# A change to a kernel

A Trainium2 kernel in raw Bass. Each change is traced through the code before it is run; then its result is given, and at the end why.

## The inputs

From the reference program:

~~~python
D_MODEL = 1024
BATCH = 1
SEQ = 256
DEPTH = 2
N_META = 16
N_A_LAYERS = DEPTH // 2
N_B_LAYERS = DEPTH - N_A_LAYERS
CONV_W = 3
N_HEADS = 8
QK_NOPE_DIM = 128
QK_ROPE_DIM = 64
V_DIM = 128
Q_RANK = 384
KV_RANK = 256
ROPE_THETA = 10000.0
Q_BLOCK = 128
N_GROUPS = 8
EXPERTS_PER_GROUP = 8
N_EXPERTS = N_GROUPS * EXPERTS_PER_GROUP
TOP_K_IN_GROUP = 2
D_EXPERT = 256
EXPERT_BLOCK = 128
NORM_EPS = 1e-6
MIX_WIDTH = 2 * D_MODEL
HEAD_DIM = 128
HGRN_WIDTH = MIX_WIDTH // 2
NSA_WIDTH = MIX_WIDTH - HGRN_WIDTH
HGRN_HEADS = HGRN_WIDTH // HEAD_DIM
NSA_HEADS = NSA_WIDTH // HEAD_DIM
NSA_KV_GROUPS = 2
NSA_HEADS_PER_GROUP = NSA_HEADS // NSA_KV_GROUPS
KV_WIDTH = NSA_KV_GROUPS * HEAD_DIM
N_BRANCHES = 3
HGRN_CHUNK = 64
CMP_BLOCK = 32
CMP_STRIDE = 16
SEL_BLOCK = 64
N_SELECT = 16
WINDOW = 512
ROPE_THETA_2 = 500000.0
ROT_DIM = HEAD_DIM // 4
FORCE_SCORE = 1e4
IN_COLS = sum(IN_SPLITS)
_drawn_inputs = setup_inputs
def setup_inputs(seed=0):
    out = dict(first_inputs(seed))
    for name, value in second_inputs(seed + 1).items():
        if name != "x":
            out[name + "_2"] = value
    return out
def setup_inputs(seed=0):
    import zlib
    import numpy as np
    out = dict(_drawn_inputs(seed))
    spreads = {}
    factors = {'kv_norm_g': 6.676,
     'ckv_norm_g': 6.503,
     'cq_norm_g': 8.0,
     'cmp_pos_k_2': 8.0,
     'cmp_b1_k_2': 64.0,
     'cmp_b1_v_2': 8.0}
    for name, (base, spread) in spreads.items():
        noise = np.random.default_rng([zlib.crc32(name.encode()), seed]).standard_normal(out[name].shape)
        drawn = base * np.exp(spread * noise) if base else spread * noise
        out[name] = __import__('jax').numpy.asarray(drawn.astype(out[name].dtype))
    for name, factor in factors.items():
        out[name] = (out[name] * factor).astype(out[name].dtype)
    return out
~~~

## The kernel

This version passes the check below. Parts that the changes do not touch are left out, as marked.

~~~python
from contextlib import ExitStack
import concourse.bass as bass
from concourse import mybir
F32 = mybir.dt.float32
BF16 = mybir.dt.bfloat16
F32R = mybir.dt.float32r
I32 = mybir.dt.int32
U32 = mybir.dt.uint32
ALU = mybir.AluOpType
ACT = mybir.ActivationFunctionType
AX = mybir.AxisListType.X
P = 128
D = 1024
DC = D // P
META = 16
SEQ = 256
T = META + SEQ
TT = 3
TP = TT * P
HEADS = 8
# ... lines 21 to 31 left out
MLA_SCALE = 192.0 ** -0.5
NSA_SCALE = 128.0 ** -0.5
# ... lines 34 to 44 left out
F_F, F_Q, F_NQ, F_KS, F_KW, F_KC, F_VC, F_HZ, F_NZ = 0, 8, 16, 24, 26, 28, 30, 32, 40
SPLITS = dict(hq=1024, hf=1024, hi=1024, hz=1024, nq=1024, kc=256, vc=256, ks=256, vs=256, kw=256, vw=256, ng=24, nz=1024)
def units_2():
# ... lines 48 to 52 left out
    for name, kind, to in (("hf", "f", F_F), ("hq", "f", F_Q), ("hi", "v", 0), ("kc", "f", F_KC), ("vc", "f", F_VC),
# ... lines 54 to 97 left out
VEC = dict(mix0=8, mix1=8, ffn0=8, ffn1=8, convw=24, kvg=8, ckvg=2, cqg=3, fing=8,
# ... lines 99 to 112 left out
        self.eng, self.seen = eng, {}
    def next(self, sem, k=1):
        self.seen[sem.name] = self.seen.get(sem.name, 0) + k
        self.eng.wait_ge(sem, self.seen[sem.name])
class Chain(Turns):
    def __init__(self, eng, sem):
        super().__init__(eng)
        self.sem = sem
    def link(self, ins, sem=None):
        sem = sem or self.sem
        ins.then_inc(sem, 1)
        self.next(sem)
def build(nc, h_in, consts_in, vecs_in, dense, experts, out):
    with ExitStack() as ctx:
        def sb(name, shape, dt=F32):
            return ctx.enter_context(nc.sbuf_tensor(name, shape, dt))
        def sem(name):
            return ctx.enter_context(nc.semaphore(name))
        def sb_both(name, shape, split=None):
            with nc.sbuf_tensor(name + "_parts", split or shape, F32R) as parts:
                pass
            return sb(name, shape), parts
        ring, ring_parts = sb_both("ring", [P, RING, UNIT])
        consts = sb("consts", [P, CONST_N])
        vecs, vecs_parts = sb_both("vecs", [P, VEC_N])
        hT = sb("hT", [P, DC, T])
        x2_flat = sb("x2", [P, DC * T])
        x2 = x2_flat[:, 0:DC * SEQ].rearrange("p (c t) -> p c t", c=DC)
# ... lines 141 to 146 stand in the diff
        wng_hi = sb("wng_hi", [P, VEC["wng0"]], F32R)
        n_last = sb("n_last", [P, 2], I32)
        arena, arena_parts = sb_both("arena", [P, ARENA], [P, (DC + 48 + 12) * SEQ])
        psum = ctx.enter_context(nc.psum_tensor("banks", [P, 8, 512], F32))
        flat = psum[:, :, :].rearrange("p b n -> p (b n)")
        def C(name):
            a, n = CONST_AT[name]
            return consts[:, a:a + n]
        def V(name, of=vecs):
            a, n = VEC_AT[name]
            return of[:, a:a + n]
        class Place:
            def __init__(self, at=0, of=None):
                self.at, self.of = at, arena if of is None else of
            def __call__(self, *shape):
                n = 1
                for k in shape:
                    n *= k
                v = self.of[:, self.at:self.at + n]
                self.at += n
                assert self.at <= ARENA, self.at
                if len(shape) == 2:
                    v = v.rearrange("p (a b) -> p a b", a=shape[0])
                if len(shape) == 3:
                    v = v.rearrange("p (a b c) -> p a b c", a=shape[0], b=shape[1])
                return v
        small_set = sem("small_set")
        eps_set, tokens_in, const_in, late_in = (sem(n) for n in ("eps_set", "tokens_in", "const_in", "late_in"))
        landed = [sem(f"landed{s}") for s in range(PAIRS_OF_SLOTS)]
        w_hi, w_ready = sem("w_hi"), sem("w_ready")
        x_hi, x_lo = sem("x_hi"), sem("x_lo")
        nrm_sq, nrm_sum, nrm_root, nrm_out = (sem(n) for n in ("nrm_sq", "nrm_sum", "nrm_root", "nrm_out"))
        dve_chain, act_chain = sem("dve_chain"), sem("act_chain")
# ... lines 180 to 188 left out
        b2 = {n: sem(f"b2_{n}") for n in (
# ... lines 190 to 192 left out
            "wo_done wo_copied x_new g_hi n_new n_hi n_lo oh_hi oh_lo on_hi on_lo").split()}
# ... lines 194 to 197 left out
        cv_yt, cv_yh, cv_n, cv_nh = a(DC, T), a(DC, T), a(DC, T), a(DC, T)
# ... lines 199 to 203 left out
        cv_ns, cv_ys = [x_upper, x_lower], [y_hi, y_lo]
# ... lines 205 to 215 left out
        ml_kv, ml_q = a(DC, T), a(DC, T)
        ml_kn, ml_qn = ml_kv, ml_q
# ... lines 218 to 220 left out
        ml_ckvn, _, ml_cqn, _ = a(2, T), a(2, T), a(3, T), a(3, T)
# ... lines 222 to 227 left out
        ml_ckv, ml_cq, ml_sq = a(2, T), a(3, T), a(5, T)
# ... lines 229 to 240 left out
        ml_os, ml_kvs, ml_qs, ml_ckvs, ml_cqs = [o_hi, o_lo], [kv_hi, kv_lo], [q_hi, q_lo], [c_hi, c_lo], [d_hi, d_lo]
        a = Place()
        b_at_0 = a.at
        b_n, b_p, b_v = a(DC, SEQ), a(48, SEQ), a(6, 2, SEQ)
# ... lines 245 to 250 left out
        b_d = hT[:, :, :].rearrange("p c t -> p (c t)")[:, 0:HEADS * SEQ]
        c1_parts = [x[:, HEADS * SEQ:HEADS * SEQ + P] for x in (hT[:, :, :].rearrange("p c t -> p (c t)"), x2_flat)]
# ... lines 253 to 259 left out
        b_ns = [p_parts[:, F_F:F_F + DC, :], n_parts]
# ... lines 261 to 277 left out
        def _(sp):
            sp.dma_start(wide(hT[:, :, :]), h_in).then_inc(tokens_in, 16)
            first_c, first_v = CONST_AT["iota"][0], VEC_AT["kvg"][0]
# ... lines 281 to 294 left out
            def experts_first(layer, units):
                for u in units:
# ... lines 297 to 339 left out
            for c in range(0, DC, 2):
                sp.wait_ge(b2["x_new"], 2 * DC + c + 2)
                sp.dma_start(out[:, c * SEQ:(c + 2) * SEQ], wide(x2[:, c:c + 2, :])).then_inc(stored, 16)
            sp.wait_ge(stored, 16 * DC // 2)
        @block.tensor
        def _(pe):
# ... lines 346 to 366 left out
            def norm_sum(sq, n, w, bank):
                for c in range(n):
                    t.next(nrm_sq)
                    m = mm(psum[:, bank, 0:w], C("ones"), sq[:, c, :], c, n)
                m.then_inc(nrm_sum, 1)
            def split(n):
                for _ in range(n):
                    t.next(x_lo)
                    yield
            def logits(layer, k):
# ... lines 377 to 379 left out
                wr = V(f"wr{layer}").rearrange("p (k n) -> p k n", k=8)
# ... lines 381 to 412 left out
            def conv():
# ... lines 414 to 416 left out
                for j in range(4):
                    for part in range(3):
                        w = unit(8, 256)
                        for half in range(2):
                            if j and part == 0:
                                pe.wait_ge(cv_y, 2 * (j - 1) + half + 1)
                            for k in range(8):
                                next(ready, None)
                                m = mm3(psum[:, 3 * half + part, 0:T], both(w, k, slice(half * P, half * P + P)), both(cv_ns, k, every), k, 8)
# ... lines 426 to 490 left out
            def mla():
# ... lines 492 to 494 left out
                for c in range(2):
                    for k in range(8):
                        next(ready, None)
                        m = mm3(psum[:, c, 0:T], both(w, k, slice(c * P, c * P + P)), both(ml_kvs, k, every), k, 8)
# ... lines 499 to 501 left out
                for c in range(2):
                    for k in range(8):
                        if c:
                            next(ready, None)
                        m = mm3(psum[:, 2 + c, 0:T], both(w, k, slice(c * P, c * P + P)), both((ml_kvs, ml_qs)[c], k, every), k, 8)
# ... lines 507 to 509 left out
                for c in range(2):
                    for k in range(8):
                        m = mm3(psum[:, 4 + c, 0:T], both(w, k, slice(c * P, c * P + P)), both(ml_qs, k, every), k, 8)
# ... lines 513 to 524 left out
                for h in range(HEADS):
                    b = tile()
                    for k in range(2):
                        next(ready, None)
                        m = mm3(psum[:, b, 0:T], both(w, k, slice(h * P, h * P + P)), both(ml_ckvs, k, every), k, 2)
# ... lines 530 to 532 left out
                for i in range(TT):
                    n = min(P, T - i * P)
                    for half in range(2):
                        b = tile()
                        for k in range(2):
                            m = mm3(psum[0:n, b, :], both(ml_ckvs, k, slice(i * P, i * P + n)), both(w, k, slice(half * 512, half * 512 + 512)), k, 2)
# ... lines 539 to 541 left out
                for h in range(HEADS // 2):
                    b = tile()
                    for k in range(3):
                        next(ready, None)
                        m = mm3(psum[:, b, 0:T], both(w, k, slice(h * P, h * P + P)), both(ml_cqs, k, every), k, 3)
                    m.then_inc(ml["pj_done"], 1)
                heads = [(h, 5) for h in range(5)] + [(h, 3) for h in range(3)]
                def queries(h, n=4):
# ... lines 550 to 554 left out
                    for k in range(3):
                        m = mm3(psum[:, b, 0:T], both(w, k, slice(at * P, at * P + P)), both(ml_cqs, k, every), k, 3)
# ... lines 557 to 607 left out
            def layer2(layer):
# ... lines 609 to 613 left out
                def normed_2(k):
                    if fresh[k]:
                        t.next(b2["n_lo"])
                        fresh[k] = False
                def bank(only=None):
# ... lines 619 to 627 left out
                def tile(u, half, only=None):
# ... lines 629 to 631 left out
                    o = psum[:, bank(only), 0:SEQ]
                    cut = slice(half * P, half * P + P)
                    for k in range(8):
                        normed_2(k)
                        if UNITS_2[u][0] == "v":
                            m = mm3(o, both(b_ns, k, cut), both(w, k, every), k, 8)
                        else:
                            m = mm3(o, both(w, k, cut), both(b_ns, k, every), k, 8)
                    m.then_inc(b2["pj_done"], 1)
                def make(what, n):
# ... lines 642 to 645 left out
                    if what == "rot":
                        pe.wait_ge(b2["pj_copied"], first_tile + MADE["unit", n])
                        src = b_p[0:32, UNITS_2[n][1]:UNITS_2[n][1] + 2, :]
                        m = mm(psum[0:32, bank(), :], C("rotn")[0:32, :], wide(src), 0, 1)
                    if what == "c1":
                        b = bank()
# ... lines 652 to 659 left out
                    if what == "c1sum":
                        o = psum[:, bank(), 0:2 * NCMP]
# ... lines 662 to 664 left out
                    if what == "c2":
                        o = psum[:, bank(), :]
                        t.next(b2["c1_ready"])
                        if n == 0:
                            m = mm(o[:, 0:2 * NCMP], V(f"w2k{layer}"), wide(n_c1[0]), 0, 1)
                        else:
                            for g in range(2):
                                m = mm(o[0:NCMP, g * P:g * P + P], n_c1[1][:, g, :], V(f"w2v{layer}"), 0, 1)
                    if what == "crot":
                        o = psum[0:32, bank(), 0:2 * NCMP]
# ... lines 675 to 679 left out
                wng = [x.rearrange("p (k n) -> p k n", k=8) for x in (wng_hi[:, :], V(f"wng{layer}", vecs_parts))]
                for i in range(2):
                    for k in range(8):
                        m = mm3(psum[:, 4, i * 24:i * 24 + 24], both(b_ns, k, slice(i * P, i * P + P)), both(wng, k, every), k, 8)
# ... lines 684 to 782 left out
                    mm(o, b_v[:, 4, 0, cut], pt[:, 0, 0:SEQ], 0, 6)
                    mm(o, b_v[:, 5, 0, cut], pt[:, 1, 0:SEQ], 1, 6)
                    mm(o[:, P:SEQ], b_v[:, 4, 1, cut], pt[:, 0, SEQ:SEQ + P], 2, 6)
                    mm(o[:, P:SEQ], b_v[:, 5, 1, cut], pt[:, 1, SEQ:SEQ + P], 3, 6)
                    for i in range(2):
                        m = mm(o[:, i * P:i * P + P], n_vc[0:NCMP, g, :], pt[0:NCMP, i, 3 * P:4 * P], 4 + i, 6)
                    m.then_inc(b2["pv_done"], 1)
                for u in range(2, 4):
                    if u == 3:
                        t.next(b2["o_n"], HEADS)
                        pe.wait_ge(b2["pj_copied"], n_tile)
                    part_out(u, 0, 0, 2 * u)
                    part_out(u, 1, 0, 2 * u + 1)
                for u in range(4):
                    part_out(u, 0, 1, 2 * u)
                    part_out(u, 1, 1, 2 * u + 1)
                pe.wait_ge(b2["wo_copied"], DC * layer + 1)
                norm_sum(b_qe, DC, SEQ, 0)
            conv()
            moe(0)
            mla()
            moe(1)
            norm_sum(squares[:, :, 0:SEQ], DC, SEQ, 0)
            layer2(0)
            layer2(1)
        @block.scalar
        def _(act):
            t = Chain(act, act_chain)
# ... lines 811 to 819 stand in the diff
            def upper(last):
                while to_split and to_split[0] <= last:
                    n = to_split.pop(0)
                    slot = n % PAIRS_OF_SLOTS
                    act.wait_ge(landed[slot], 16 * (n // PAIRS_OF_SLOTS + 1))
                    copy(ring_parts[:, PAIRS_OF_SLOTS + slot, :], ring[:, slot, :]).then_inc(w_hi, 1)
            def upper_chunk(parts, whole, c):
                copy(parts[0][:, c, :], whole[:, c, :]).then_inc(x_hi, 1)
            def conv():
                t.next(tokens_in, 16)
                for c in range(DC):
                    square(squares[:, c, :], hT[:, c, :])
                upper(0)
                t.next(eps_set)
                norm_root(D, T, 7)
                upper(1)
                for c in range(DC):
                    t.next(nrm_out)
                    upper_chunk(cv_ns, cv_n, c)
                for j in range(4):
                    upper(3 * j + 3)
                    for half in range(2):
                        act.wait_ge(cv_pe, 6 * j + 3 + half)
                        copy(cv_csb[:, half, :], psum[:, 3 * half + 1, 0:T]).then_inc(cv_c, 1)
                    upper(3 * j + 4)
                    for half in range(2 if j else 0):
                        t.next(cv_y)
                        upper_chunk(cv_ys, cv_yt, 2 * j - 2 + half)
# ... lines 848 to 850 left out
            def moe(layer):
                s = moe_sem[layer]
                after = (CONV_UNITS, FIRST_2)[layer]
                for c in range(DC):
                    upper(min(after - 2 + c // 2, after - 1))
                    t.next(pr_add)
                    square(squares[:, c, :], hT[:, c, :])
                act.wait_ge(route["lg_done"], layer + 1)
                for rows, at, n in ((P, 0, TT - 1), (T - (TT - 1) * P, TT - 1, 1)):
                    m = act.activation(r_t[0:rows, at:at + n], psum[0:rows, 0, TT * 72 + at:TT * 72 + at + n], ACT.Sqrt,
                                       scale=1.0 / D, bias=eps[0:rows, :])
                m.then_inc(route["r_root"], 1)
                for n in range(2):
                    act.wait_ge(route["dg_ready"], 2 * layer + n + 1)
                    act.activation(wide(r8[2 + 4 * n]), wide(r8[1 + 4 * n]), ACT.Exp).then_inc(route["exp_done"], 1)
                act.wait_ge(route["xr_done"], layer + 1)
                for i in range(TT):
                    m = act.activation(mo_row[:, i, :], flat[:, 512 + i * D:512 + i * D + D], ACT.Copy, scale=r_t[:, i:i + 1])
# ... lines 869 to 883 left out
                for c in range(DC):
                    act.wait_ge(s["add_done"], n * DC + (c + 2))
                    if layer:
                        square(squares[:, c, 0:SEQ], hT[:, c, META:T])
                    else:
                        square(squares[:, c, :], hT[:, c, :])
            def mla():
# ... lines 891 to 893 left out
                for parts, whole in ((ml_kvs, ml_kv), (ml_qs, ml_q)):
                    for c in range(DC):
                        t.next(nrm_out)
                        upper_chunk(parts, whole, c)
# ... lines 898 to 900 left out
                for i in range(2):
                    copy(ml_ckv[:, i, :], psum[:, i, 0:T])
# ... lines 903 to 906 left out
                copy(ml_cq[:, 2, :], psum[:, 3, 0:T]).then_inc(ml["a_copied"], 1)
                norm_root(256, T, 7)
                for c in range(2):
                    t.next(nrm_out)
                    upper_chunk(ml_ckvs, ml_ckvn, c)
# ... lines 912 to 914 left out
                for i in range(2):
                    copy(ml_cq[:, i, :], psum[:, 4 + i, 0:T])
                    square(ml_sq[:, 2 + i, :], psum[:, 4 + i, 0:T])
                square(ml_sq[:, 4, :], ml_cq[:, 2, :])
# ... lines 919 to 932 left out
                def exps(h):
                    _, least, total = ml_st[h % 2]
                    t.next(ml["mx_ready"])
                    for i in range(TT):
                        n, keys = min(P, T - i * P), min(T, i * P + P)
                        b, at, to_ = 2 * (h % 2) + i // 2, (0, P, 0)[i], (0, P, 3 * P)[i]
                        m = act.activation(ml_e[h % 2][0:n, to_:to_ + keys], psum[0:n, b, at:at + keys], ACT.Exp,
                                           scale=MLA_SCALE, bias=least[0:n, i:i + 1], accum_out=total[0:n, i:i + 1])
                    m.then_inc(ml["e_done"], 1)
                for k in range(21):
                    if k == HEADS:
                        norm_root(384, T, 7)
                        for c in range(3):
                            t.next(nrm_out)
                            upper_chunk(ml_cqs, ml_cqn, c)
# ... lines 948 to 964 left out
            def land(what, n, layer, halves=(0, 1), only=None):
# ... lines 966 to 968 left out
                for half in halves if what == "unit" else (0,):
# ... lines 970 to 984 left out
                    if what == "c1sum":
                        act.activation(wide(n_c1[n]), psum[:, b, 0:2 * NCMP], ACT.Identity, bias=V(f"b1{'kv'[n]}{layer}"))\
# ... lines 987 to 990 left out
                        act.activation(wide(n_ce), wide(n_c1[n]), ACT.Exp, scale=-1.0).then_inc(b2["c1_exp"], 1)
# ... lines 992 to 1000 left out
            def layer2(layer):
                for c in range(DC):
                    t.next(b2["x_new"])
                    square(b_qe[:, c, :], x2[:, c, :])
                norm_root(D, SEQ, 7)
                for c in range(DC):
                    t.next(b2["n_new"])
                    copy(b_ns[0][:, c, :], b_n[:, c, :]).then_inc(b2["n_hi"], 1)
                if layer == 0:
                    t.next(b2["lb_d"])
                    act.activation(wide(b_lbt), wide(b_lbt), ACT.Exp).then_inc(b2["lb_e"], 1)
# ... lines 1012 to 1017 left out
                act.activation(wide(b_k), f, ACT.Sigmoid, scale=-1.0).then_inc(b2["sig_done"], 1)
# ... lines 1019 to 1023 left out
                act.activation(wide(b_g), wide(b_g), ACT.Ln).then_inc(b2["ln_done"], 1)
# ... lines 1025 to 1027 left out
                for job in range(9):
                    if job < 8:
                        for x in half_d:
                            t.next(b2["lv_d"])
                            act.activation(x, x, ACT.Exp).then_inc(b2["lv_e"], 1)
# ... lines 1033 to 1035 left out
                def gate(units):
                    act.wait_ge(b2["pj_copied"], n_tile)
                    for _, u in units:
                        x = wide(b_p[:, UNITS_2[u][1]:UNITS_2[u][1] + 2, :])
                        act.activation(x, x, ACT.Silu).then_inc(b2["z_ready"], 1)
                def exps(h):
                    _, least, total = n_st[h % 2]
                    t.next(b2["mx_ready"])
                    for br in range(2):
                        for i, at, n in ((0, 0, P), (1, P, SEQ)):
                            c = 2 * br + i
                            m = act.activation(n_e[h % 2][:, br, at:at + n], psum[:, 2 * (h % 2) + br, at:at + n], ACT.Exp,
                                               scale=NSA_SCALE, bias=least[:, c:c + 1], accum_out=total[:, c:c + 1])
# ... lines 1049 to 1051 left out
                act.activation(wide(n_cs), wide(n_cs), ACT.Exp).then_inc(b2["ce_done"], 1)
# ... lines 1053 to 1059 left out
                t.link(act.activation(wide(b_qe), flat[:, 2048:4096], ACT.Ln, scale=1.0 / P, bias=eps[:, :]))
                act.activation(wide(b_qe), wide(b_qe), ACT.Exp, scale=-0.5).then_inc(b2["oroot"], 1)
# ... lines 1062 to 1092 left out
            conv()
            moe(0)
            mla()
            moe(1)
            upper(FIRST_2)
            norm_root(D, SEQ, 0)
            upper(FIRST_2 + 1)
            layer2(0)
            layer2(1)
        @block.gpsimd
        def _(gp):
            t = Turns(gp)
            n_unit = 0
            def lower(lo, whole, hi):
                return gp.tensor_tensor(lo, whole, hi, ALU.subtract)
            def split_unit():
                nonlocal n_unit
                slot, n_unit = n_unit % PAIRS_OF_SLOTS, n_unit + 1
                t.next(w_hi)
                lower(ring_parts[:, slot, :], ring[:, slot, :], ring_parts[:, PAIRS_OF_SLOTS + slot, :])\
                    .then_inc(w_ready, 1)
            def layer2(layer):
                nonlocal n_unit
                if layer:
                    gp.wait_ge(b2["ng_done"], layer)
                else:
                    t.next(b2["x_new"])
                gates, hi = V(f"wng{layer}"), wng_hi[:, :]
# ... lines 1121 to 1137 stand in the diff
                        at = slice(2 * HGRN_AT[h], 2 * HGRN_AT[h] + 2)
                        lower(b_ohs[1][:, at, :], b_p[:, F_HZ + at.start:F_HZ + at.stop, :], b_ohs[0][:, at, :])\
                            .then_inc(b2["oh_lo"], 1)
                    split_unit()
                    t.next(b2["on_hi"])
                    lower(b_ons[1][:, h, :], b_p[:, F_NZ + h, :], b_ons[0][:, h, :]).then_inc(b2["on_lo"], 1)
                for _ in range(4):
                    split_unit()
            def split_chunks(parts, whole, chunks, done=None):
                for c in chunks:
                    t.next(done or x_hi)
                    lower(parts[1][:, c, :], whole[:, c, :], parts[0][:, c, :]).then_inc(x_lo, 1)
# ... lines 1150 to 1177 stand in the diff
            layer2(0)
            layer2(1)
# ... lines 1180 to 1191 stand in the diff
            def ts(o, a, s1, op1, s2=None, op2=None, sem=None):
                t.link(v.tensor_scalar(o, a, s1, s2, op1, op2) if op2 else v.tensor_scalar(o, a, s1, None, op1), sem)
            def stt(o, a, s, b, op1, op2, sem=None):
                t.link(v.scalar_tensor_tensor(o, a, s, b, op1, op2), sem)
            def red(o, a, op, sem=None):
                t.link(v.tensor_reduce(o, a, AX, op), sem)
            def rep(a, n):
                return a.unsqueeze(len(a.shape)).to_broadcast([*a.shape, n])
            def rep_mid(a, n):
                return a.unsqueeze(1).to_broadcast([a.shape[0], n, a.shape[1]])
            def residual(layer):
                s = moe_sem[layer]
                gain = V(f"ffn{layer}")
                for c in range(DC):
                    t.next(pr_done)
                    if c == 0:
                        v.memset(mo_n[:, :, T:TP], 0.0)
                        v.memset(r_t, 1.0)
                    if c == 1:
                        v.memset(mo_sw[:, :], 0.0).then_inc(s["sw_ready"], 1)
                        v.memset(mo_stw, 0.0).then_inc(s["stw_done"], 1)
                    if c == 2:
                        v.memset(mo_y[:, 0:512], 0.0).then_inc(s["ya_ready"], 1)
                        v.memset(mo_y[:, 512:1024], 0.0).then_inc(s["yd_ready"], 1)
                    tt(hT[:, c, :], hT[:, c, :], psum[:, 6 + c % 2, 0:T], ALU.add, pr_add)
                    v.tensor_scalar(mo_n[:, c, 0:T], hT[:, c, :], gain[:, c:c + 1], None, ALU.mult).then_inc(route["x_gain"], 1)
            def conv():
                t.link(v.memset(eps[:, :], EPS), eps_set)
# ... lines 1220 to 1226 stand in the diff
                        c = 2 * j + half
                        t.next(cv_c)
                        v.wait_ge(cv_pe, 6 * j + 5 + half)
                        tt(cv_z[:, 2:T + 2], cv_csb[:, half, :], psum[:, 3 * half + 2, 0:T], ALU.mult)
                        ts(cv_t, cv_z[:, 0:T], cw[:, 0, c:c + 1], ALU.mult)
                        for k in range(1, 3):
                            stt(cv_t, cv_z[:, k:T + k], cw[:, k, c:c + 1], cv_t, ALU.mult, ALU.add)
                        tt(cv_yt[:, c, :], cv_t, psum[:, 3 * half, 0:T], ALU.mult, cv_y)
                residual(0)
            def moe(layer):
                s = moe_sem[layer]
                if layer == 0:
                    t.next(late_in, 48)
                v.wait_ge(route["lg_done"], layer + 1)
                v.wait_ge(route["r_root"], layer + 1)
                t.link(v.reciprocal(r_t, r_t), route["r_ready"])
                lg = mo_lg
                tt(lg, psum[:, 0, 0:TT * 72].rearrange("p (t n) -> p t n", t=TT), rep(r_t, 72), ALU.mult)
                revidx = rep_mid(C("revidx"), TT)
                def first(oh, x, i):
                    stt(r8[9], x, 0.0, revidx, ALU.is_equal, ALU.mult)
                    red(r1[i], r8[9], ALU.max)
                    tt(oh, r8[9], rep(r1[i], 8), ALU.is_equal)
                gmax, gsum, pg = r1[0], r1[1], r1[2]
                red(gmax, lg[:, :, 0:8], ALU.max)
                tt(r8[1], lg[:, :, 0:8], rep(gmax, 8), ALU.subtract, route["dg_ready"])
                grp = r8[3]
                first(grp, r8[1], 9)
# ... lines 1255 to 1258 left out
                tt(r8[5], r8[4], rep(r1[3], 8), ALU.subtract, route["dg_ready"])
# ... lines 1260 to 1265 left out
                tt(r8[0], prob, rep(r1[6], 8), ALU.subtract)
# ... lines 1267 to 1275 left out
                t.link(v.reciprocal(pg, r1[7]))
# ... lines 1277 to 1289 left out
                def add(i, c):
                    v.wait_ge(s["cmb_done"], i * DC + c + 1)
                    v.tensor_tensor(hT[:, c, :], hT[:, c, :], psum[:, 6 + c % 2, 0:T], ALU.add).then_inc(s["add_done"], 1)
# ... lines 1293 to 1298 left out
                t.link(v.tensor_copy(n_last[:, layer:layer + 1], r_c))
                t.link(v.tensor_copy(n_iter[:, layer:layer + 1], r_n), route["iter_ready"])
                v.wait_ge(route["iter_ready"], layer + 1)
                n = v.value_load(n_iter[0:1, layer:layer + 1], min_val=QUADS, max_val=QUADS * ROUNDS)
                with v.Fori(0, n) as i:
                    v.wait_ge(s["st_ready"], i + 1)
                    v.wait_ge(s["stw_done"], i + 1)
                    v.tensor_tensor(mo_stw, mo_st, rep(mo_w[:, :, bass.ds((i % QUADS) * 4, 4)], SLOT), ALU.mult)\
                     .then_inc(s["stw_ready"], 1)
                    v.wait_ge(s["prep_done"], i + 1)
                    v.wait_ge(s["stw_ready"], i + 1)
                    slots(((i + 1) % QUADS) * 4, ((i + 1) // QUADS) * SLOT)
                    v.wait_ge(s["silu_done"], i + 1)
                    v.tensor_tensor(mo_h, mo_silu, psum[:, 3, 256:512], ALU.mult).then_inc(s["h_ready"], 1)
                    v.wait_ge(s["ht_done"], i + 1)
                    v.tensor_copy(wide(mo_ht), psum[:, 3, 0:256]).then_inc(s["ht_ready"], 1)
                    v.wait_ge(s["add_done"], i * DC + 1)
                    for c in range(DC):
                        add(i, c)
                    v.wait_ge(s["used"], i * QU + QU)
                    v.tensor_copy(mo_y[:, 512:1024], psum[:, 5, :]).then_inc(s["yd_ready"], 1)
                v.wait_ge(s["add_done"], n * DC + 1)
                for c in range(DC):
                    add(n, c)
                v.wait_ge(s["add_done"], n * DC + (DC + 1))
            def rope(x, rot, cos, sin, tmp, sem=None):
                tt(tmp, rot, sin, ALU.mult)
                tt(x, x, cos, ALU.mult)
                tt(x, x, tmp, ALU.add, sem)
            def mla():
                for st in ml_st:
# ... lines 1330 to 1342 stand in the diff
                    mx, least, _ = ml_st[h % 2]
                    t.next(ml["sc_done"])
                    for i in range(TT):
                        n, keys = min(P, T - i * P), min(T, i * P + P)
                        b, at = 2 * (h % 2) + i // 2, (0, P, 0)[i]
# ... lines 1348 to 1356 stand in the diff
                    for i in range(TT):
# ... lines 1358 to 1363 stand in the diff
            def bounds():
                lg = V("lbl").rearrange("p (l c) -> p l c", l=2)
                tt(b_bl, lg[:, 0], lg[:, 1], ALU.max)
                tt(b_lbt, lg, rep_mid(b_bl, 2), ALU.subtract, b2["lb_d"])
                t.next(b2["lb_e"])
                tt(b_bl, b_lbt[:, 0], b_lbt[:, 1], ALU.add)
                t.link(v.reciprocal(b_bl, b_bl))
                tt(b_lbt, b_lbt, rep_mid(b_bl, 2), ALU.mult)
                tt(b_lb[:, 0], b_lbt[:, 0], b_lbt[:, 0], ALU.subtract)
                tt(b_lb[:, 1], b_lbt[:, 0], b_lbt[:, 1], ALU.add)
                tt(b_lb[:, 1], b_lb[:, 1], b_lbt[:, 0], ALU.subtract)
                ts(b_lb, b_lb, 0.0, ALU.max)
                ts(b_lbi, b_lb, -1.0, ALU.mult, 1.0, ALU.add)
            def layer2(layer):
# ... lines 1378 to 1384 stand in the diff
                t.next(b2["sig_done"])
                tt(b_g, b_g, rep(b_lbi[:, layer], SEQ), ALU.mult)
                tt(b_g, b_g, rep(b_lb[:, layer], SEQ), ALU.add)
                ts(b_g, b_g, LN_LEAST, ALU.max, sem=b2["lin_ready"])
                tt(b_k, b_k, rep(b_lbi[:, layer], SEQ), ALU.mult)
                t.next(b2["ln_done"])
                for h in range(HEADS):
                    m = v.tensor_tensor_scan(b_b[:, h, :], C("reset"), b_g[:, h, :], 0.0, ALU.mult, ALU.add)
                t.link(m)
                q = b_p[:, F_Q:F_Q + HEADS, :]
                landed_by("unit", 7)
                masks = C("lev").rearrange("p (j t) -> p j t", j=7).bitcast(U32)
                def decay(job, part):
                    b, d = wide(b_b[:, 4 * part:4 * part + 4, :]), b_d[:, part * D:part * D + D]
                    if job < len(LEVELS):
                        n = LEVELS[job]
                        x, o = (y.rearrange("p (k n) -> p k n", n=n) for y in (b, d))
                        ref = x[:, :, n // 2 - 1:n // 2].to_broadcast([P, D // n, n // 2])
                        v.tensor_tensor(o[:, :, 0:n // 2], ref, x[:, :, 0:n // 2], ALU.subtract)
                        tt(o[:, :, n // 2:n], x[:, :, n // 2:n], ref, ALU.subtract, b2["lv_d"])
                        return
                    end = CHUNK - 1
                    if job == 6:
                        x, o = (y.rearrange("p (k c n) -> p k c n", c=2, n=CHUNK) for y in (b, d))
                        v.tensor_tensor(o[:, :, 0], x[:, :, 0, end:].to_broadcast([P, PAIRS // 2, CHUNK]), x[:, :, 0], ALU.subtract)
                        t.link(v.tensor_copy(o[:, :, 1], x[:, :, 1]), b2["lv_d"])
                        return
                    x, o = (y.rearrange("p (h c n) -> p h c n", c=4, n=CHUNK) for y in (b, d))
                    tt(b_bl[:, 0:4], x[:, :, 0, end], x[:, :, 1, end], ALU.add)
                    v.tensor_tensor(o[:, :, 0], rep(b_bl[:, 0:4], CHUNK), x[:, :, 0], ALU.subtract)
                    v.tensor_tensor(o[:, :, 1], x[:, :, 1, end:].to_broadcast([P, 4, CHUNK]), x[:, :, 1], ALU.subtract)
                    v.tensor_copy(o[:, :, 2], x[:, :, 2])
                    tt(o[:, :, 3], x[:, :, 3], x[:, :, 2, end:].to_broadcast([P, 4, CHUNK]), ALU.add, b2["lv_d"])
                def gather(job):
                    for part in range(2):
                        t.next(b2["lv_mm"])
                        if job == 7:
                            at = 2048 + part * 4 * P
                            t.link(v.tensor_copy(wide(b_ax[:, 4 * part:4 * part + 4, :]), flat[:, at:at + 4 * P]), b2["lv_at"])
# ... lines 1424 to 1426 left out
                        t.link(v.copy_predicated(b_at[:, 8 * part:8 * part + 8, :], rep_mid(mask, 8),
# ... lines 1428 to 1432 left out
                def positions(kv):
                    landed_by("unit", (U_KC, U_VC)[kv])
                    x = b_p[:, (F_KC, F_VC)[kv]:(F_KC, F_VC)[kv] + 2, :]
                    pos = V(f"pos{'kv'[kv]}{layer}").rearrange("p (l o) -> p l o", l=2)
# ... lines 1437 to 1440 left out
                    t.link(m, b2["kp_ready"])
                for job in range(9):
# ... lines 1443 to 1447 left out
                    for what, n in JOBS[job - 1] if job else []:
                        if what == "rot":
                            rope_unit(n)
                        if what == "c1sum":
                            t.next(b2["c1_exp"])
                            ts(n_ce, n_ce, 1.0, ALU.add)
                            t.link(v.reciprocal(n_ce, n_ce))
# ... lines 1455 to 1471 left out
                def maxima(h):
                    mx, least, _ = n_st[h % 2]
                    t.next(b2["sc_done"])
                    for br in range(2):
                        for i, at, n in ((0, 0, P), (1, P, SEQ)):
                            c = 2 * br + i
                            m = v.tensor_reduce(mx[:, c:c + 1], psum[:, 2 * (h % 2) + br, at:at + n], AX, ALU.max)
                    t.link(m)
                    ts(least, mx, -NSA_SCALE, ALU.mult, sem=b2["mx_ready"])
# ... lines 1481 to 1487 left out
                t.link(m)
                maxima(0)
                red(n_cmx, each, ALU.max)
                tt(each, each, rep(n_cmx, NCMP), ALU.subtract, b2["cs_ready"])
# ... lines 1492 to 1494 left out
                t.link(m)
                red(n_csum, each, ALU.add)
                ts(n_csum, n_csum, 1e-30, ALU.max)
                t.link(v.reciprocal(n_csum, n_csum))
# ... lines 1499 to 1503 left out
                maxima(1)
                def gated(u):
                    v.wait_ge(b2["z_ready"], 8 * layer + (BEFORE_HEADS + IN_HEADS).index(("unit", u)) + 1)
                def output(h):
                    t.next(b2["pv_done"])
                    tile = b_p[:, F_NZ + h, :]
                    gated(U_NZ + h // 2)
                    tt(tile, tile, psum[:, 6, 0:SEQ], ALU.mult, b2["o_n"])
                for h in range(HEADS):
                    e, (_, _, total), pt = n_e[h % 2], n_st[h % 2], n_pt[h % 2]
                    t.next(b2["e_done"])
                    t.link(v.reciprocal(total, total))
                    total = total.rearrange("p (b i) -> p b i", b=2)
                    tt(total, total, n_gate[:, :, 3 * h + 1:3 * h + 3].rearrange("p i b -> p b i"), ALU.mult)
                    v.tensor_tensor(e[:, :, 0:P], e[:, :, 0:P], rep(total[:, :, 0], P), ALU.mult)
                    tt(e[:, :, P:3 * P], e[:, :, P:3 * P], rep(total[:, :, 1], SEQ), ALU.mult, b2["p_ready"])
                    if h == 0:
                        t.next(b2["oroot"])
                        stt(wide(b_ke), wide(b_ke), V(f"on{layer}"), wide(b_qe), ALU.mult, ALU.mult)
                    if h in HGRN_AT:
                        u = HGRN_AT[h]
                        gated(U_HZ + u)
                        hz = b_p[:, F_HZ + 2 * u:F_HZ + 2 * u + 2, :]
                        tt(hz, hz, b_ke[:, 2 * u:2 * u + 2, :], ALU.mult, b2["o_h"])
                    t.next(b2["pt_done"])
                    v.tensor_copy(pt[:, 1, 0:3 * P], psum[:, 5, 0:3 * P]).then_inc(b2["ptb_copied"], 1)
                    v.tensor_copy(pt[0:NCMP, 1, 3 * P:4 * P], psum[0:NCMP, 5, 3 * P:4 * P]).then_inc(b2["ptb_copied"], 1)
                    if h + 2 < HEADS:
                        maxima(h + 2)
                    output(h)
# ... lines 1534 to 1539 stand in the diff
                     .then_inc(dve_chain, 1)
                for c in range(DC):
                    t.next(dve_chain)
                    v.tensor_tensor(x2[:, c, :], x2[:, c, :], y[:, c, :], ALU.add).then_inc(b2["x_new"], 1)
                t.next(b2["x_new"], DC)
            flat_tmp = wide(mo_tmp)
            conv()
# ... lines 1547 to 1553 stand in the diff
            layer2(1)
def constants():
    import numpy as np
    f = np.float32
    p = np.arange(P)
    out = {}
    out["ident"] = np.eye(P)
    out["ones"] = np.ones((P, P))
    out["upper"] = np.triu(np.ones((P, P)), 1)
    out["iota"] = np.broadcast_to(np.arange((ROUNDS + 1) * SLOT), (P, (ROUNDS + 1) * SLOT))
    out["rounds"] = np.broadcast_to(np.arange(ROUNDS) * SLOT, (P, ROUNDS))
    out["revidx"] = np.broadcast_to(8 - np.arange(8), (P, 8))
    out["valid"] = (p[:, None] + P * np.arange(TT) < T)
    token = p[:, None] + P * np.arange(TT)
    out["stack"] = p[:, None] % SLOT == np.arange(2 * NCMP)
    out["mask"] = np.where(p <= p[:, None], 0.0, MASKED)
    ended = 16 * np.arange(NCMP) + 31 <= token[:, :2, None]
    out["cmask"] = np.where(ended, 0.0, MASKED).reshape(P, -1)
    out["cvalid"] = ended.reshape(P, -1)
    out["reset"] = np.broadcast_to(np.arange(SEQ) % CHUNK != 0, (P, SEQ))
    levels = [(p[:, None] // n == p // n) & (p[:, None] % n < n // 2) & (p % n >= n // 2) for n in LEVELS + (P,)]
    out["lev"] = np.concatenate(levels, axis=1)
    def rotation(half, heads=1):
        m = np.zeros((P, 2 * half * heads))
        for h in range(heads):
            at = np.arange(half) + 2 * half * h
            m[at + half, at] = -1
            m[at, at + half] = 1
# ... lines 1582 to 1594 left out
def laid_out(x):
# ... lines 1596 to 1604 left out
    v = {"convw": np.concatenate([columns(w) for w in x["conv_w"][0, :, 0]], axis=1),
         "kvg": columns(x["kv_norm_g"]), "ckvg": columns(x["ckv_norm_g"]), "cqg": columns(x["cq_norm_g"][0]),
         "fing": columns(x["final_norm_g"]),
         "lbl": np.concatenate([columns(a) for a in x["hgrn_lb_logits_2"]], axis=1)}
    for i in range(2):
        v[f"mix{i}"], v[f"ffn{i}"] = columns(x["norm_mix_g"][i]), columns(x["norm_ffn_g"][i])
        v[f"pre{i}"], v[f"post{i}"] = columns(x["pre_norm_2"][i]), columns(x["post_norm_2"][i])
# ... lines 1612 to 1657 left out
~~~

## The check

Each version is built for the chip and then run in the instruction-level simulator with its race detector on. The run must end, and the outputs must be finite and agree with the reference within bounds. A version can fail by a data race, a semaphore race, a deadlock, NaN or inf, wrong values, a read of memory that it has not written, or a refusal by the build. The simulator fills memory that was never written with NaN and refuses most reads of bytes that still belong to an earlier tile.

## Change 1, to the kernel above

~~~diff
--- before.py
+++ after.py
@@ -141,6 +141,7 @@
         squares = x2_flat[:, :].rearrange("p (c t) -> p c t", c=DC)
         root = sb("root", [P, T])
         eps = sb("eps", [P, 1])
+        eps_root = sb("eps_root", [P, 1])
         n_iter = sb("n_iter", [P, 2], I32)
         small = {n: sb(f"{n}_bf16", [P, P], BF16) for n in ("ident", "ones", "upper", "mask")}
         chosen = sb("chosen", [P, TT, NE], BF16)
@@ -811,9 +812,9 @@
             def square(o, i):
                 act.activation(o, i, ACT.Square).then_inc(nrm_sq, 1)
             def norm_root(n, w, bank):
+                act.activation(eps_root[:, :], eps[:, :], ACT.Sqrt)
                 t.next(nrm_sum)
-                t.link(act.activation(root[:, 0:w], psum[:, bank, 0:w], ACT.Ln, scale=1.0 / n, bias=eps[:, :]))
-                act.activation(root[:, 0:w], root[:, 0:w], ACT.Exp, scale=-0.5).then_inc(nrm_root, 1)
+                act.activation(root[:, 0:w], psum[:, bank, 0:w], ACT.Sqrt, scale=1.0 / n, bias=eps[:, :]).then_inc(nrm_root, 1)
             def copy(o, i):
                 return act.activation(o, i, ACT.Copy)
             to_split = [*range(FIRST_2), *splits_2(0), *splits_2(1)]
@@ -1121,17 +1122,11 @@
                 gp.tensor_copy(hi, gates).then_inc(b2["g_hi"], 1)
                 t.next(b2["g_hi"])
                 lower(V(f"wng{layer}", vecs_parts), gates, hi)
-                units = 0
                 for what, n in FIRST + [m for job in JOBS for m in job] + BEFORE_HEADS + IN_HEADS[:2]:
                     if what == "c1":
                         n_unit += 1
                     if what == "unit":
                         split_unit()
-                        units += 1
-                        if units == 1:
-                            for c in range(DC):
-                                t.next(b2["n_hi"])
-                                lower(b_ns[1][:, c, :], b_n[:, c, :], b_ns[0][:, c, :]).then_inc(b2["n_lo"], 1)
                 for h in range(HEADS):
                     if h in HGRN_AT:
                         t.next(b2["oh_hi"])
@@ -1150,28 +1145,19 @@
             def units(n):
                 for _ in range(n):
                     split_unit()
-            units(1)
-            split_chunks(cv_ns, cv_n, range(DC))
-            units(1)
+            units(2)
             t.next(const_in, 32)
             t.next(late_in, 48)
             for n, x in small.items():
                 at = SMALL_AT.get(n, (0,))[0]
                 gp.tensor_copy(x[:, :], whole_small[:, at:at + P] if n in SMALL else C(n)).then_inc(small_set, 1)
+            t.next(x_hi, DC)
             for j in range(4):
                 units(3)
                 split_chunks(cv_ys, cv_yt, (2 * j - 2, 2 * j - 1) if j else ())
             split_chunks(cv_ys, cv_yt, (DC - 2, DC - 1))
             units(2)
-            units(1)
-            split_chunks(ml_kvs, ml_kv, range(DC))
-            units(1)
-            split_chunks(ml_qs, ml_q, range(DC))
-            units(2)
-            split_chunks(ml_ckvs, ml_ckvn, range(2))
-            units(1)
-            split_chunks(ml_cqs, ml_cqn, range(3))
-            units(4)
+            units(9)
             for first, end in ((0, 2), (2, 5), (5, HEADS)):
                 split_chunks(ml_os, ml_o, range(first, end), ml["o_ready"])
                 units(1)
@@ -1180,12 +1166,18 @@
         @block.vector
         def _(v):
             t = Chain(v, dve_chain)
-            def norm(x, n, w, outs):
+            def norm(x, n, w, outs, hi=x_hi, lo=x_lo):
                 t.next(nrm_root)
-                for o, gain, signal in outs:
-                    for c in range(n):
-                        v.scalar_tensor_tensor(o[:, c, 0:w], x[:, c, :], gain[:, c:c + 1], root[:, 0:w], ALU.mult, ALU.mult)\
-                         .then_inc(signal, 1)
+                t.link(v.reciprocal(root[:, 0:w], root[:, 0:w]))
+                for o, gain, signal, parts in outs:
+                    for c in range(n + 1):
+                        if c < n:
+                            v.scalar_tensor_tensor(o[:, c, 0:w], x[:, c, :], gain[:, c:c + 1], root[:, 0:w], ALU.mult, ALU.mult)\
+                             .then_inc(signal, 1)
+                        if parts and c:
+                            t.next(hi)
+                            v.tensor_tensor(parts[1][:, c - 1, :], o[:, c - 1, 0:w], parts[0][:, c - 1, :], ALU.subtract)\
+                             .then_inc(lo, 1)
                     t.next(signal, n)
             def tt(o, a, b, op, sem=None):
                 t.link(v.tensor_tensor(o, a, b, op), sem)
@@ -1220,7 +1212,7 @@
                 t.link(v.memset(cv_z[:, 0:2], 0.0))
                 t.next(tokens_in, 16)
                 t.next(const_in, 32)
-                norm(hT[:, :, :], DC, T, [(cv_n, V("mix0"), nrm_out)])
+                norm(hT[:, :, :], DC, T, [(cv_n, V("mix0"), nrm_out, cv_ns)])
                 cw = V("convw").rearrange("p (k c) -> p k c", k=3)
                 for j in range(4):
                     for half in range(2):
@@ -1330,13 +1322,14 @@
                     for x in st:
                         v.memset(x, 1.0)
                 t.link(v.memset(ml_krz, 0.0))
-                norm(hT[:, :, :], DC, T, [(ml_kv, V("kvg"), nrm_out), (ml_q, V("mix1"), nrm_out)])
-                norm(ml_ckv, 2, T, [(ml_ckvn, V("ckvg"), nrm_out)])
+                t.next(x_hi, DC)
+                norm(hT[:, :, :], DC, T, [(ml_kv, V("kvg"), nrm_out, ml_kvs), (ml_q, V("mix1"), nrm_out, ml_qs)])
+                norm(ml_ckv, 2, T, [(ml_ckvn, V("ckvg"), nrm_out, ml_ckvs)])
                 t.next(ml["krot_done"])
                 rope(ml_kr, psum[:, 6, 0:T], C("cosm"), C("sinm"), ml_rt[:, 0, :])
                 t.link(v.tensor_copy(ml_krz[0:64, 0, :], ml_kr[0:64, :]))
                 t.link(v.tensor_copy(ml_krz[64:P, 1, :], ml_kr[64:P, :]), ml["kr_ready"])
-                norm(ml_cq, 3, T, [(ml_cqn, V("cqg"), nrm_out)])
+                norm(ml_cq, 3, T, [(ml_cqn, V("cqg"), nrm_out, ml_cqs)])
                 t.next(ml["rot_done"])
                 rope(ml_qr, psum[:, 4:8, 0:T], rep_mid(C("cosm"), 4), rep_mid(C("sinm"), 4), ml_rt, ml["q_ready"])
                 def maxima(h):
@@ -1348,9 +1341,7 @@
                         m = v.tensor_reduce(mx[0:n, i:i + 1], psum[0:n, b, at:at + keys], AX, ALU.max)
                     t.link(m)
                     ts(least, mx, -MLA_SCALE, ALU.mult, sem=ml["mx_ready"])
-                maxima(0)
-                maxima(1)
-                for h in range(HEADS):
+                def probs(h):
                     e, (_, _, total) = ml_e[h % 2], ml_st[h % 2]
                     t.next(ml["e_done"])
                     t.link(v.reciprocal(total, total))
@@ -1358,6 +1349,12 @@
                         n, keys, at = min(P, T - i * P), min(T, i * P + P), (0, P, 3 * P)[i]
                         m = v.tensor_scalar(e[0:n, at:at + keys], e[0:n, at:at + keys], total[0:n, i:i + 1], None, ALU.mult)
                     t.link(m, ml["p_ready"])
+                maxima(0)
+                maxima(1)
+                probs(0)
+                for h in range(HEADS):
+                    if h + 1 < HEADS:
+                        probs(h + 1)
                     if h + 2 < HEADS:
                         maxima(h + 2)
                 residual(1)
@@ -1378,7 +1375,7 @@
                 made = LAYER_TILES * layer
                 def landed_by(what, n):
                     v.wait_ge(b2["pj_copied"], made + MADE[what, n])
-                norm(x2, DC, SEQ, [(b_n, V(f"pre{layer}"), b2["n_new"])])
+                norm(x2, DC, SEQ, [(b_n, V(f"pre{layer}"), b2["n_new"], b_ns)], b2["n_hi"], b2["n_lo"])
                 if layer == 0:
                     bounds()
                 t.link(v.memset(wide(b_at), 0.0), b2["lin_ready"])
@@ -1534,6 +1531,7 @@
                 t.next(b2["wo_copied"], DC)
                 y = b_p[:, 0:DC, :]
                 t.next(nrm_root)
+                t.link(v.reciprocal(root[:, 0:SEQ], root[:, 0:SEQ]))
                 gain = V(f"post{layer}")
                 for c in range(DC):
                     v.scalar_tensor_tensor(y[:, c, :], y[:, c, :], gain[:, c:c + 1], root[:, 0:SEQ], ALU.mult, ALU.mult)\
@@ -1547,7 +1545,7 @@
             moe(0)
             mla()
             moe(1)
-            norm(hT[:, :, META:T], DC, SEQ, [(x2, V("fing"), b2["x_new"])])
+            norm(hT[:, :, META:T], DC, SEQ, [(x2, V("fing"), b2["x_new"], None)])
             for x in c1_parts:
                 t.link(v.memset(x, 0.0))
             layer2(0)
~~~

### Trace

1. Hunks in order.
- New SBUF tensor `eps_root` [P,1] F32.
- `norm_root` (ACT): a Sqrt from `eps` into `eps_root`, then one Sqrt from PSUM into `root` with `nrm_root`. Ln, link and Exp go.
- gpsimd `layer2`: the `n_hi`/`n_lo` block goes.
- gpsimd main: the splits of `cv_ns`, `ml_kvs`, `ml_qs`, `ml_ckvs`, `ml_cqs` go. `units(2)`, `t.next(x_hi, DC)` and `units(9)` stand in.
- Vector `norm`: reciprocal of `root`, and the low parts subtracted there, with waits on `hi` and increments of `lo`.
- Calls of `norm` in conv, mla, layer2 and the final norm take `parts`. mla adds `t.next(x_hi, DC)`.
- mla: `probs(h)` split out and run one head earlier.
- layer2 tail: a reciprocal of `root`.

2. `eps_root`. Is `eps` written before the Sqrt reads it? `t.link(v.memset(eps[:, :], EPS), eps_set)` writes it and ACT does `t.next(eps_set)` before its first `norm_root`. `eps_root` is only written, always by ACT. Between two writes ACT waits on `nrm_out` or `n_new`, which DVE raises after `nrm_root`, an increment on a later ACT instruction. The Trainium skill's PSUM page calls ScalarE's queue strict FIFO. The growth is 4 bytes per partition before padding; the total cannot be formed from the printed lines.

3. `root` values. Ln then Exp(-0.5) gave 1/sqrt(mean+eps). Now Sqrt gives sqrt(mean+eps), so every reader needs a reciprocal. The printed readers are `norm` and the layer2 tail. `norm` does `t.link(v.reciprocal(...))` once, outside `for o, gain, signal, parts in outs`, so mla's two outputs share one inversion. The tail adds its own after `t.next(nrm_root)`. The output normalisation uses `flat[:, 2048:4096]` into `b_qe` with its own Ln and Exp, and is untouched. No reader is left uninverted or inverted twice. The argument is positive, so no NaN.

4. Read after write of `root` on DVE. `link` increments `dve_chain` and waits for it before the first `scalar_tensor_tensor`. In the tail, the following instructions carry `.then_inc(dve_chain, 1)` and are met by `t.next(dve_chain)`. The reciprocal raised and consumed its own count, so `seen` stays aligned. ACT overwrites `root` next only after waiting for all of `nrm_out` (kv and q: 16, then ckv: 2), or `n_new`, or `x_new`, all behind the reads.

5. The loop in `norm`, n=8. c=0: stt into o[0], `nrm_out` 1. c=1: stt into o[1], then wait `x_hi`≥1. ACT does `t.next(nrm_out)`, copies chunk 0, raises `x_hi`. DVE then subtracts chunk 0. c=4: stt o[4], wait 4, subtract chunk 3. c=8: no stt, wait 8, subtract chunk 7. The own-engine read of o[c-1] is ordered through `nrm_out`, ACT and `x_hi`. If the low part lies on the whole value, the copy by ACT has finished too, and input and output coincide element for element.
Could it lock? ACT needs only `nrm_out` c+1, raised before the wait for it. `upper(1)` before it waits for `landed`, a DMA whose slot is not held by DVE.

6. Count of `x_hi` on both waiters. ACT raises 8 (cv_n), 8 (cv_y), 8 (kv), 8 (q), 2, 3: total 37. DVE: conv reaches 8, `t.next(x_hi, DC)` makes 16, kv 24, q 32, ckv 34, cq 37. gpsimd: `t.next(x_hi, DC)` makes 8, then the `cv_ys` chunks 9 to 16. Its later `ml_os` splits use `ml["o_ready"]`. All agree.

7. `x_lo` now has two incrementing engines. Can a gpsimd increment meet a wait meant for DVE? DVE gives 1 to 8. gpsimd gives 9 only after `x_hi`≥9, raised by ACT after `cv_y`, which DVE raises after its eight subtractions, and after PE's `cv_pe`, which needs all eight chunks. DVE's 17 follows layer 1's `nrm_root`, after conv's output projection, for which PE consumed 16. The `ml_os` increments follow attention, which follows PE's waits on the cq chunks up to 37. The two sources never overlap.

8. Unit counts in gpsimd. Conv before: 1+1, now 2. mla before: 1+1+2+1+4 = 9, now `units(9)`. Each still waits `w_hi`, raised by ACT after `landed`. Running ahead of the x splits only frees `w_ready` earlier. `small` copies wait `const_in` 32 and `late_in` 48; moving them earlier leaves those waits in place. What `whole_small` overlays is left out.

9. Removed `n_lo` from gpsimd: did PE rely on it for the low part of `wng`? `lower(V(f"wng{layer}", vecs_parts), gates, hi)` raises nothing. It precedes gpsimd's first `split_unit()` of the layer, whose `w_ready` comes on a later instruction. The skill's GPSIMD page has each core take instructions in turn, and completion requires all eight, so that `w_ready` covers the lower. The wng matmuls use `b_ns` without `normed_2`, which implies that tiles, and therefore units, go first; the calls themselves are left out. `n_hi` counts on DVE are 8 per layer, matched by ACT's 8 copies.

10. `probs` order. Before: m0 m1 p0 m2 p1 m3. Now: m0 m1 p0 p1 m2 p2 m3, ending h=5: p6 m7, h=6: p7, h=7: nothing. Does p1 before m2 lock? p1 needs `e_done` 2, from ACT's exps(1), needing `mx_ready` 2 from m1, already done. Only exps(2) needs m2. The ACT and PE interleaving is partly left out, but ACT takes exps in order, so exps(1) cannot stand behind exps(2).
Statistics: m2 writes `mx`, `least` of set 0 after p0 waited `e_done` 1. exps(2) overwrites `total` and `e` of set 0 after m2, hence after p0; PE's read of `e` is guarded by lines not shown and no earlier write is introduced. p7 touches `ml_e[1]` after `e_done` 8. `p_ready` rises 1 to 8 in head order, as PE takes it.

11. Operands. The subtraction has SBUF operands starting at partition 0, so the quadrant warning for VectorE does not apply. Widths are T, or SEQ for `b_ns`, equal on all three. The output is the F32R view, as gpsimd wrote. With `None`, the final norm skips the parts. ckv (n=2) and cq (n=3) wait for 2 and 3 from ACT's `range(2)` and `range(3)`.

12. Weighing. No printed line gives a fault. The riskiest new access is DVE's subtraction with `x_lo` shared by two engines; it is closed by `t.next(hi)` and the `cv_y` to `x_hi` order. The remaining risk is in the omitted ACT/PE head schedule and overlays. The forecast is that the version passes.

Verdict before the run: it passes the check (chance of passing: 86 in 100).

### Result

The version passed the check.

## Why change 1 passed

A near version failed with a data race:

~~~text
RaceCondition: Single-core race (core 0)
READ(arena) without proper synchronization with prior op WRITE(arena) which is DVE instruction #347, but this READ is only synchronized with DVE instructions through #346.
[cut]
~~~

From that version to this one:

~~~diff
--- before.py
+++ after.py
@@ -1323,4 +1323,5 @@
                         v.memset(x, 1.0)
                 t.link(v.memset(ml_krz, 0.0))
+                t.next(x_hi, DC)
                 norm(hT[:, :, :], DC, T, [(ml_kv, V("kvg"), nrm_out, ml_kvs), (ml_q, V("mix1"), nrm_out, ml_qs)])
                 norm(ml_ckv, 2, T, [(ml_ckvn, V("ckvg"), nrm_out, ml_ckvs)])
~~~

The subtractions moved from gpsimd to the Vector engine, so that engine must keep its own count of `x_hi`. `Turns.next` waits for `seen` plus k, as the code states. Conv's `norm` takes the Vector engine to 8. ACT then raises eight more for the `cv_yt` chunks, which gpsimd splits and `norm` never waits for. The added `t.next(x_hi, DC)` in `mla` brings the Vector engine to 16, so the first `t.next(hi)` for `ml_kv` waits for 17, ACT's copy of chunk 0.

The near version lacks only that line. There the wait is for 9, which conv's `cv_y` chunks have already met. The subtraction then reads `o[:, 0, 0:w]` with nothing to order it after the `scalar_tensor_tensor` that wrote it. This fits the message: an arena READ, a prior WRITE by DVE #347, and synchronization only through #346, likely the linked `reciprocal`. The pair is likely, as the message does not name the reader.

The same early wait would also leave ACT's copy into `parts[0]` unordered with the read. That second pair is not in the message. The deciding rule, that a read after a write by the same Vector engine needs a wait or an explicit drain, fits the message, and the VectorE page has the hazard for two consecutive ops.

On a chip. No chip run of this version is shown, and a pass in the simulator leaves that open.

The trace in hindsight. The forecast was right. Step 6 decided it: "`t.next(x_hi, DC)` makes 16, kv 24, q 32, ckv 34, cq 37", with 8+8+8+8+2+3 = 37, and step 5 gave the chain through ACT that each wait must carry. Step 12 does not name the `mla` line that aligns the count.

Step 2 is false in "Between two writes ACT waits on `nrm_out` or `n_new`". Between the final `norm_root(D, SEQ, 0)` and the one in `layer2(0)`, ACT waits on `b2["x_new"]`, which the final `norm` raises. The conclusion stands.

Steps 8, 9 and 10 leaned on left-out overlays, tile calls and PE guards. The pass answers them for the simulator only.

To carry over. When work moves to another engine that keeps its own semaphore count, list every increment of that semaphore, including those for chunks still handled elsewhere, and check that the new waiter skips exactly those.
